# A change to a kernel

A Trainium2 kernel in raw Bass. Each change is traced through the code before it is run; then its result is given, and at the end why.

## The inputs

From the reference program:

~~~python
D_MODEL = 1024
BATCH = 1
SEQ = 512
DEPTH = 1
DEC_BATCH = 1
DEC_SEQ = 64
PAST_LEN = 256
CHUNK = 64
Q_BLOCK = 128
N_MEM = 256
FOX_HEADS = 8
FOX_HEAD_DIM = 64
FOX_WIDTH = FOX_HEADS * FOX_HEAD_DIM
MLA_HEADS = 8
MLA_NOPE_DIM = 64
MLA_ROPE_DIM = 32
MLA_V_DIM = 64
MLA_WIDTH = MLA_HEADS * MLA_V_DIM
MLA_Q_RANK = 384
MLA_KV_RANK = 256
MIX_WIDTH = FOX_WIDTH + MLA_WIDTH
MEM_HEADS = 4
MEM_HEAD_DIM = 128
MEM_WIDTH = MEM_HEADS * MEM_HEAD_DIM
D_FF = -(-8 * D_MODEL // (3 * 256)) * 256
ROPE_THETA = 10000.0
RMS_EPS = 1e-6
FORGET_BIAS_INIT = 3.0
FOX_SCALE = FOX_HEAD_DIM ** -0.5
MLA_SCALE = (MLA_NOPE_DIM + MLA_ROPE_DIM) ** -0.5
MEM_SCALE = MEM_HEAD_DIM ** -0.5
IN_SPLITS = (FOX_WIDTH, FOX_WIDTH, FOX_WIDTH, FOX_HEADS, MLA_Q_RANK, MLA_KV_RANK, MLA_ROPE_DIM)
IN_WIDTH = 3 * FOX_WIDTH + FOX_HEADS + MLA_Q_RANK + MLA_KV_RANK + MLA_ROPE_DIM
kernel_name = "hybrid_fox_mla_streaming_step"
~~~

The reference program's inputs, by name, type and shape:

~~~text
x_prompt: float32 [1, 512, 1024]
x_sample: float32 [1, 64, 1024]
mem_prompt: float32 [1, 256, 1024]
cache_fox_k: float32 [1, 1, 256, 8, 64]
cache_fox_v: float32 [1, 1, 256, 8, 64]
cache_fox_logf: float32 [1, 1, 256, 8]
cache_mla_ckv: float32 [1, 1, 256, 256]
cache_mla_kr: float32 [1, 1, 256, 32]
cache_mem_k: float32 [1, 1, 256, 4, 128]
cache_mem_v: float32 [1, 1, 256, 4, 128]
g_mix: float32 [1, 1024]
w_in: float32 [1, 1024, 2216]
b_f: float32 [1, 8]
g_cq: float32 [1, 384]
w_uq: float32 [1, 384, 768]
g_ckv: float32 [1, 256]
w_ukv: float32 [1, 256, 1024]
g_fox_out: float32 [1, 512]
g_mla_out: float32 [1, 512]
w_o: float32 [1, 1024, 1024]
g_mem_src: float32 [1, 1024]
w_mk: float32 [1, 1024, 512]
w_mv: float32 [1, 1024, 512]
g_mem: float32 [1, 1024]
w_mq: float32 [1, 1024, 512]
w_mo: float32 [1, 512, 1024]
g_ffn: float32 [1, 1024]
w_gate: float32 [1, 1024, 2816]
w_up: float32 [1, 1024, 2816]
w_down: float32 [1, 2816, 1024]
g_final: float32 [1024]
~~~

## The kernel

This version passes the check below. Parts that the changes do not touch are left out, as marked.

~~~python
from contextlib import ExitStack
import numpy as np
import concourse.bass as bass
from concourse import mybir
F32 = mybir.dt.float32
F32R = mybir.dt.float32r
BF16 = mybir.dt.bfloat16
ALU = mybir.AluOpType
ACT = mybir.ActivationFunctionType
AX = mybir.AxisListType.X
D = 1024
TP, TS = 512, 64
T = TP + TS
HT = T // 2
PAST = 256
NK = TP + PAST + TS
# ... lines 17 to 21 left out
KT = D // 128
FT = FF // 128
TT = 5
# ... lines 25 to 40 left out
Y_POOL = 2
# ... lines 42 to 59 left out
G_MIX, G_CQ, G_CKV, G_OUT, G_MEM, G_FFN, G_FIN, G_SRC, G_BF = 0, 8, 11, 13, 21, 29, 37, 45, 53
# ... lines 61 to 67 left out
def build(nc, i_, o_, cum_dram):
# ... lines 69 to 80 left out
    gains, c = place("gains", [128, 64], F32, c)
    small, c = place("small", [128, 96], F32, c)
    ones, c = place("ones", [128, 8], F32, c)
    rstd, c = place("rstd", [128, T], F32, c)
    sqbase = c
    sqacc, c = place("sqacc", [128, TT * 128], F32, c)
    tmpbase = c
    tmp2, c = place("tmp2", [128, 2, T], F32, c)
# ... lines 89 to 116 left out
    xb, _ = place("xb", [128, KT, T], F32, xbase)
# ... lines 118 to 173 left out
    hf, c2 = place("hf", [128, KT, T], F32, rbase + 4 * T * 4)
# ... lines 175 to 189 left out
    with ExitStack() as ctx:
        ps = ctx.enter_context(nc.psum_tensor("ps", [128, 8, 512], F32))
# ... lines 192 to 202 left out
        def need(eng, s, value, i=0, per=0):
            if isinstance(i, int):
                if value + per * i > 0:
                    eng.wait_ge(s, value + per * i)
            else:
                eng.wait_ge(s, i * per + value)
# ... lines 209 to 216 left out
        s_init, s_mask, s_zero = sem("s_init"), sem("s_mask"), sem("s_zero")
# ... lines 218 to 220 left out
        n_col, n_sd, n_rc, n_row, n_rs, s_rc2 = (sem("n_col"), sem("n_sd"), sem("n_rc"), sem("n_row"), sem("n_rs"),
                                                 sem("s_rc2"))
        r_x, r_sq, r_acc, r_hi, r_lo = sem("r_x"), sem("r_sq"), sem("r_acc"), sem("r_hi"), sem("r_lo")
# ... lines 224 to 252 left out
        s_gr, s_hf, s_silu, y_pool, s_hidhi, s_hidlo = (sem("s_gr"), sem("s_hf"), sem("s_silu"), sem("y_pool"), sem("s_hidhi"),
                                                     sem("s_hidlo"))
        w_load = [sem("w_load0"), sem("w_load1")]
        w_vec, w_copy, t_f, x_hf, s_dsc = sem("w_vec"), sem("w_copy"), sem("t_f"), sem("x_hf"), sem("s_dsc")
        s_y, s_yst, d_half = sem("s_y"), sem("s_yst"), sem("d_half")
        past = slice(T, NK)
# ... lines 259 to 283 left out
        x_low = slice(0, HT)
        x_high = slice(HT, T)
# ... lines 286 to 321 left out
        def low_done(eng, j, p):
            if j in W_POOL:
                reach(eng, g_lo, 4 + W_POOL[j], 3, p)
            elif p == (0, None):
# ... lines 326 to 357 left out
        def half_a(c):
            return slice(64 * (c % 2), 64 * (c % 2) + 64)
        def half_b(c):
            return slice(64 - 64 * (c % 2), 128 - 64 * (c % 2))
# ... lines 362 to 364 left out
        def _(pe):
# ... lines 366 to 370 left out
            def wide(pair, kn, w, x, first=True, last=True, k0=0, wait_k=None):
                for k in range(kn):
                    if wait_k is not None:
                        wait_k(k)
                    for half in range(2):
                        c = slice(half * HT, half * HT + HT)
# ... lines 377 to 390 left out
            pe.wait_ge(s_init, 1)
            for _ in range(WARM):
                nc.tensor.matmul(ps[0:64, 7, 0:64], sqacc[:, T:T + 64], sqacc[:, T:T + 64], start=True, stop=True)
            for b in range(4):
                for kk in range(2):
# ... lines 396 to 398 left out
                    elif k == 1 or kk == 0:
# ... lines 400 to 403 left out
                    for m, half in order:
# ... lines 405 to 408 left out
                            c = slice(half * HT, half * HT + HT)
# ... lines 410 to 418 left out
            pe.wait_ge(s_init, 1)
            pe.wait_ge(s_cqlo, 1)
            pe.wait_ge(s_cqsq, 1)
            columns(0, sqacc).then_inc(n_col, 1)
# ... lines 423 to 427 left out
            spread(rows2(0), small[:, S_RCM:S_RCM + 5], range(TT)).then_inc(n_row, 1)
# ... lines 429 to 431 left out
            pe.wait_ge(n_rs, 1)
# ... lines 433 to 436 left out
            for c in range(4):
# ... lines 438 to 446 left out
                if c == 0:
# ... lines 448 to 450 left out
                    columns(5, sqacc, at=5).then_inc(s_ccol, 1)
                elif c == 1:
# ... lines 453 to 456 left out
                elif c == 2:
# ... lines 458 to 465 left out
            def scores(s):
# ... lines 467 to 473 left out
                elif u == 0 and c >= H:
# ... lines 475 to 487 left out
                q = slice(128 * u, 128 * u + n)
                ks = slice(0, w) if u < 4 else slice(TP, NK)
# ... lines 490 to 495 left out
                if masked:
                    new = slice(w - n, w) if u < 4 else slice(0, TS)
# ... lines 498 to 500 left out
            def turn(s):
# ... lines 502 to 507 left out
                elif s % 2 == 0:
# ... lines 509 to 548 left out
            def head_part(i, bank, k0):
                b, half = B_QK + 3 + i // 2, i % 2
                c = slice(half * HT, half * HT + HT)
# ... lines 552 to 555 left out
            def filler(s):
# ... lines 557 to 568 left out
                for h, at in enumerate(UQ_AT):
                    if s in (at, at + 1):
# ... lines 571 to 573 left out
                        c = slice(half * HT, half * HT + HT)
# ... lines 575 to 594 left out
                for p, at in enumerate(RB_AT):
# ... lines 596 to 600 left out
                    elif s == at + 1:
                        mm = nc.tensor.transpose(ps[:, bank, 0:128], rb[:, 4, :, :].rearrange("p a b -> p (a b)"), ident[:, :])
                if s == FC_AT:
                    pe.wait_ge(s_oacc, 3)
                    mm = columns(bank, sqacc)
# ... lines 606 to 610 left out
                for m, at in enumerate(WO_AT):
                    if s in (at, at + 1):
# ... lines 613 to 615 left out
                        c = slice(half * HT, half * HT + HT)
# ... lines 617 to 627 left out
            for s in range(LAST):
# ... lines 629 to 641 left out
                elif s == 87:
# ... lines 643 to 645 left out
                elif s == 90:
                    pe.wait_ge(n_rc, 2)
                    spread(ps[:, 5, :], small[:, S_MRC:S_MRC + 2], range(2)).then_inc(n_row, 1)
                elif s == 91:
                    memory_keys(1)
                elif s == 93:
                    pe.wait_ge(s_oacc, 6)
                    pe.wait_ge(n_rs, 2)
                    columns(4, sqacc).then_inc(n_col, 1)
                elif s == 95:
# ... lines 656 to 659 left out
            spread(rows2(4), small[:, S_RCC:S_RCC + 5], range(TT)).then_inc(n_row, 1)
            def mixed(m):
# ... lines 662 to 665 left out
                elif m == 1:
                    pe.wait_ge(s_mkev, 2)
                elif m == 2:
                    pe.wait_ge(s_mkev, 4)
                else:
                    pe.wait_ge(r_acc, m - 3) if m > 3 else pe.wait_ge(r_sq, 1)
# ... lines 672 to 674 left out
            def memory_values(c):
                b = B_MV[c]
                pe.wait_ge(f_lo, b + 1)
                if c == 0:
                    pe.wait_ge(n_rs, 3)
# ... lines 680 to 692 left out
            def query(m, k0, k1, wait_k=None):
# ... lines 694 to 696 left out
                for k in range(k0, k1):
                    if wait_k is not None:
                        wait_k(k)
                    for half in range(2):
                        c = slice(half * HT, half * HT + HT)
# ... lines 702 to 705 left out
            pe.wait_ge(r_acc, 6)
            query(0, 0, 8, lambda k: pe.wait_ge(r_lo, k + 1))
            pe.wait_ge(r_acc, 7)
            columns(2, sqacc).then_inc(n_col, 1)
            memory_values(3)
            pe.wait_ge(n_rc, 4)
            spread(rows2(2), small[:, S_RCC:S_RCC + 5], range(TT)).then_inc(n_row, 1)
            pe.wait_ge(r_acc, 7)
            query(1, 0, 8)
            def mscores(s):
# ... lines 716 to 720 left out
                if s < 2:
                    pe.wait_ge(n_rs, 4)
                else:
                    pe.wait_ge(m_ex, s - 1)
                ks = slice(0, 256) if u < 4 else slice(256, 512)
                q = slice(128 * u, 128 * u + n)
                product(ps[0:n, 2 + s % 2, 0:256], (mqh[:, h, q], mql[:, h, q]), (kmh[:, h, ks], kml[:, h, ks]),
                        True, True).then_inc(m_qk, 1)
            def mturn(s):
# ... lines 730 to 734 left out
                elif s % 2 == 0:
# ... lines 736 to 742 left out
            def mvalues(h):
# ... lines 744 to 751 left out
                e = slice(128 * h, 128 * h + 128)
# ... lines 753 to 761 left out
            def memout(m, k0=0, k1=4):
                b, pair = B_MO + m // 2, PAIR_MO[m]
                if k0 == 0:
# ... lines 765 to 767 left out
                    elif m == 1:
                        pe.wait_ge(m_ex, 5 * MH)
                    elif m == 2:
                        pe.wait_ge(m_pta, 5 * MH // 2)
                        pe.wait_ge(m_ptv, 5 * MH // 2)
                    elif m > 3:
                        pe.wait_ge(r_x, 8 + m - 3)
                for k in range(k0, k1):
                    if m < 2:
                        pe.wait_ge(m_olo, k + 1)
                    for half in range(2):
                        c = slice(half * HT, half * HT + HT)
# ... lines 780 to 807 left out
            for c in range(4):
                pe.wait_ge(g_lo, c + 1)
                pe.wait_ge(r_x, 8 + (7, 6, 5, 8)[c])
                if c == 2:
                    pe.wait_ge(n_rs, 5)
                for k in range(KT):
                    if c == 0:
                        pe.wait_ge(r_lo, 8 + k + 1)
                    if c == 1 and k == 4:
# ... lines 817 to 820 left out
                        mm.then_inc(n_row, 1)
                    for half in range(2):
                        cc = slice(half * HT, half * HT + HT)
# ... lines 824 to 826 left out
                if c == 0:
                    pe.wait_ge(r_acc, 7 + 7)
                    pe.wait_ge(r_x, 8 + 8)
                    columns(7, sqacc, at=HT + 192).then_inc(n_col, 1)
            def seven(p):
                for j in range(7):
# ... lines 833 to 838 left out
                    elif j == 0:
                        reach(pe, w_copy, 2, 3, back(p))
                    elif j < 6:
# ... lines 842 to 856 left out
            def down_part(n, k0, k1):
# ... lines 858 to 860 left out
                for k in range(k0, k1):
# ... lines 862 to 864 left out
                    for half in range(2):
                        cc = slice(half * HT, half * HT + HT)
                        mm = product(ps[:, 4 * (m % 2) + 2 + half, 0:HT], [ffw(n, lo, DOWN_K[c], 128)[:, k, :] for lo in (0, 1)],
                                     [h_tile(t)[:, cc], hidlo[:, t, cc]], t == 0, t == FT - 1)
                if k1 == DOWN_K[c]:
                    mm.then_inc(g_used, 1)
            pe.wait_ge(w_vec, V_LAST + V_OVER[V_U3])
            for c in range(2):
                for k in range(0, DOWN_K[c], 2):
                    down_part(2 * c, k, k + 2)
                    down_part(2 * c + 1, k, k + 2)
            for n in range(4, 3 * KT - 3):
                m, c = DOWN[n]
                if m >= 2 and c == 0:
# ... lines 879 to 885 stand in the diff
                mm.then_inc(n_col, 1)
            def last_rows(half):
                pe.wait_ge(n_rc, 6 + half)
                for n in range(3):
                    at = S_LRC + 3 * half + n
                    mm = nc.tensor.transpose(ps[:, half, 96 * n:96 * n + 96], small[0:96, at:at + 1].to_broadcast([96, 128]),
                                             ident[0:96, 0:96])
                mm.then_inc(n_row, 1)
            pe.wait_ge(r_x, 16 + KT - 2)
            for half in range(2):
                cc = slice(half * HT, half * HT + HT)
                for c in range(3):
                    n, kn = 3 * (KT - 1) + c, DOWN_K[c]
                    if half == 0:
                        pe.wait_ge(g_lo, 4 + 3 * NW + n + 1)
                    for k in range(kn):
                        t = sum(DOWN_K[:c]) + k
                        mm = product(ps[:, 6 + half, 0:HT], [ffw(n, lo, kn, 128)[:, k, :] for lo in (0, 1)],
                                     [h_tile(t)[:, cc], hidlo[:, t, cc]], t == 0, t == FT - 1)
                        if half == 1 and t == 6:
                            last_columns(0)
                        elif half == 1 and t == 13:
                            last_rows(0)
                    if half == 1:
# ... lines 910 to 916 stand in the diff
                nc.tensor.matmul(ps[0:96, 5, n:n + 1], sqacc[:, at], ones[:, 0:1], start=True, stop=False)
                mm = nc.tensor.matmul(ps[0:96, 5, n:n + 1], tmp2[:, 0, at], ones[:, 0:1], start=False, stop=True)
            mm.then_inc(n_col, 1)
            last_rows(1)
            for n in range(3):
                at = S_LRC + 3 + n
                mm = nc.tensor.transpose(ps[:, 3, 96 * n:96 * n + 96], small[0:96, at:at + 1].to_broadcast([96, 128]), ident[0:96, 0:96])
            mm.then_inc(n_row, 1)
        @block.scalar
        def _(act):
            copy = ACT.Copy
            def activation(out, src, func=copy, **kw):
                return nc.scalar.activation(out, src, func, **kw)
            def split(b):
                act.wait_ge(f_load[b % 2], 16 * (b // 2 + 1))
                if b >= 3:
                    used(act, b - 3)
                n = BLOCK_COLS[b]
                activation(whi[:, b % 3, 0:n], wraw[:, b % 2, 0:n]).then_inc(f_hi, 1)
            eps = small[:, S_EPS:S_EPS + 1]
            def deviation(out, src, n):
                return activation(out, src, ACT.Sqrt, bias=eps, scale=1.0 / n)
# ... lines 939 to 941 left out
            for j in range(KT):
                c = slice(0, T)
                if j == 0:
                    act.wait_ge(z_x, 16)
                    activation(hhi[:, 0, 0:HT], xs[:, 0, 0:HT], scale=gains[:, G_MIX:G_MIX + 1]).then_inc(z_hi, 1)
                    c = slice(HT, T)
                act.wait_ge(s_x[j], 16)
                activation(hhi[:, j, c], xs[:, j, c], scale=gains[:, G_MIX + j:G_MIX + j + 1]).then_inc(s_hhi, 1)
                if j == 0:
                    act.wait_ge(f_load[0], 16)
                    activation(whi[:, 0, 384:768], wraw[:, 0, 384:768]).then_inc(f_hi, 1)
                if j in (1, 3):
                    split(1 + j // 2)
# ... lines 955 to 963 stand in the diff
            used(act, 3)
            activation(halves(cqhi[:, 1, :]), two(1), scale=gains[:, G_CQ + 1:G_CQ + 2]).then_inc(s_cqhi, 1)
            act.wait_ge(s_acc, 7)
            activation(halves(tmp2[:, 0, :]), two(1), ACT.Square).then_inc(s_cqsq, 1)
            split(5)
            act.wait_ge(n_col, 1)
            deviation(small[:, S_RCM:S_RCM + 5], ps[:, 0, 0:5], D).then_inc(n_sd, 1)
            used(act, B_CQ2)
            activation(halves(cqhi[:, 2, :]), two(3), scale=gains[:, G_CQ + 2:G_CQ + 3]).then_inc(s_cqhi, 1)
            activation(halves(tmp2[:, 1, :]), two(3), ACT.Square).then_inc(s_cqsq, 1)
            split(6)
            for j in range(2):
                used(act, B_CKV + j)
                activation(halves(ckvf[:, j, 0:T]), two((1, 3)[j])).then_inc(s_kvev, 1)
                if j == 0:
                    activation(halves(sqacc[:, 0:T]), two(1), ACT.Square).then_inc(s_kvsq, 1)
                    split(7)
                else:
                    act.wait_ge(s_cqacc, 1)
                    activation(halves(tmp2[:, 0, :]), two(3), ACT.Square).then_inc(s_kvsq, 1)
            split(8)
            split(9)
            act.wait_ge(s_lat, 1)
            activation(small[:, S_T10:S_T10 + 10], small[:, S_T10:S_T10 + 10], ACT.Sqrt, bias=eps).then_inc(s_lsd, 1)
            split(10)
            act.wait_ge(s_cv, 48)
            act.wait_ge(s_init, 2)
# ... lines 991 to 996 left out
            split(11)
# ... lines 998 to 1000 left out
            split(12)
            split(13)
# ... lines 1003 to 1024 left out
            split(14)
            key_hi(0)
            key_hi(1)
            split(15)
            def expo(s):
# ... lines 1030 to 1032 left out
                need(act, s_tr, s - 4)
# ... lines 1034 to 1048 left out
            def high(j):
                act.wait_ge(s_fev, nth(RB_AT[j] + 1) + 1)
                activation(hhi[:, j, :], out_of(j), scale=gains[:, G_OUT + j:G_OUT + j + 1]).then_inc(s_ohi, 1)
                if j == 0:
                    act.wait_ge(x_qlo, H)
                    act.wait_ge(x_qdup, H)
                    activation(sqacc[:, 0:T], out_of(j), ACT.Square).then_inc(s_osq, 1)
                elif j == 4:
                    act.wait_ge(s_fdone, nth(FC_AT) + 1)
                    activation(sqacc[:, 0:T], out_of(j), ACT.Square).then_inc(s_osq, 1)
                else:
# ... lines 1060 to 1063 left out
                    need(act, s_oacc, j - 2 if j < 4 else j - 3)
                    activation(tmp2[:, j % 2, :], out_of(j), ACT.Square).then_inc(s_osq, 1)
# ... lines 1066 to 1070 left out
            for s in range(LAST + 1):
# ... lines 1072 to 1098 left out
                if s in SPLIT_AT:
                    split(SPLIT_AT[s])
# ... lines 1101 to 1111 left out
                if s in (70, 71):
                    k = 4 * (s - 70)
                    act.wait_ge(s_qk, 70)
                    activation(msq[:, k:k + 4, :].rearrange("p a b -> p (a b)"), memf[:, k:k + 4, :].rearrange("p a b -> p (a b)"),
                               ACT.Square).then_inc(s_mmact, 1)
                if 74 <= s < 82:
                    k = s - 74
                    activation(memh[:, k, :], memf[:, k, :], scale=gains[:, G_SRC + k:G_SRC + k + 1]).then_inc(s_mmact, 1)
# ... lines 1120 to 1123 left out
            split(33)
            split(34)
            memory_key_hi(0)
            memory_key_hi(1)
            for m in range(8):
                act.wait_ge(r_x, m + 1)
                if m == 0:
                    activation(sqacc[:, 0:T], xa[:, 0, :], ACT.Square).then_inc(r_sq, 1)
                else:
                    need(act, r_acc, m - 2)
                    activation(two(PAIR_WOM[m]), halves(xa[:, m, :]), ACT.Square).then_inc(r_sq, 1)
                if m < 4:
                    activation(hhi[:, m, :], xa[:, m, :], scale=gains[:, G_MEM + m:G_MEM + m + 1]).then_inc(r_hi, 1)
                if m == 1:
                    split(35)
                    split(36)
                    memory_key_hi(2)
                elif m == 3:
                    split(37)
                    split(38)
                    memory_key_hi(3)
                elif m == 5:
                    split(39)
                    split(40)
            used(act, B_WOM[3])
            for m in range(4, 8):
                activation(hhi[:, m, :], xa[:, m, :], scale=gains[:, G_MEM + m:G_MEM + m + 1]).then_inc(r_hi, 1)
            split(41)
            split(42)
            act.wait_ge(n_col, 4)
            deviation(small[:, S_COL:S_COL + 5], ps[:, 2, 0:5], D).then_inc(n_sd, 1)
            split(43)
# ... lines 1156 to 1158 left out
            for t in range(2):
                activation(vmf[:, t, :], ps[:, 4 + t, :], scale=small[:, S_MRC + t:S_MRC + t + 1]).then_inc(s_mvev, 1)
            split(44)
            act.wait_ge(s_mqev, 2)
            activation(mqh[:, 1, :], mqf[:, 1, :]).then_inc(s_mqhi, 1)
            for s in range(5 * MH + 5):
# ... lines 1165 to 1171 left out
                if s < 5 * MH:
                    n = tok(u)
                    act.wait_ge(m_mx, s + 1)
                    need(act, m_tr, s - 4)
                    at = S_SUM + 10 * (h % 2) + 2 * u
                    activation(mprobs[0:n, u, :], ps[0:n, 2 + s % 2, 0:256], ACT.Exp,
                               bias=small[0:n, S_NMAX + u:S_NMAX + u + 1], accum_out=small[0:n, at:at + 1]).then_inc(m_ex, 1)
                if s in (1, 6, 21):
                    split(45 + s // 6 - s // 12)
                if s in (7, 12):
                    m = 2 + s // 12
                    act.wait_ge(s_mqev, m + 1)
                    activation(mqh[:, m, :], mqf[:, m, :]).then_inc(s_mqhi, 1)
                if s in (9, 14, 19, 24):
                    h = s // 5 - 1
                    act.wait_ge(m_pv, h + 1)
                    activation(mohi[:, h, :], rows2(6)).then_inc(m_ohi, 1)
# ... lines 1189 to 1194 stand in the diff
                    activation(sqacc[:, 0:T], xb[:, 0, :], ACT.Square).then_inc(r_sq, 1)
                else:
                    need(act, r_acc, 7 + m - 2)
                    activation(tmp2[:, m % 2, :], xb[:, m, :], ACT.Square).then_inc(r_sq, 1)
                activation(hhi[:, m, :], xb[:, m, :], scale=gains[:, G_FFN + m:G_FFN + m + 1]).then_inc(r_hi, 1)
# ... lines 1200 to 1217 stand in the diff
            def op_high(j, p):
                raw = w_raw(p)
                if p == (0, None):
                    act.wait_ge(g_used, (1, 1, 2, 2, 3, 3, 4)[j])
                else:
                    reach(act, g_used, 4 + j + 1, 7, back(p))
                if j in (0, 1, 5):
                    act.wait_ge(w_load[p[0] % 2], 32 * (p[0] // 2 + 1)) if p[1] is None else \
                        act.wait_ge(w_load[p[0] % 2], p[1] * 32 + 32 * (p[0] // 2 + 1))
                    src = raw[:, 1, 512:1024] if j == 5 else raw[:, 0, 512 * j:512 * j + 512]
                else:
                    n = W_SUM[j]
# ... lines 1230 to 1247 left out
            def gate_silu(q):
# ... lines 1249 to 1252 left out
                activation(tmp2[:, 0, :], tmp2[:, 0, :], ACT.Silu).then_inc(w_copy, 2 if q[1] is None else 1)
            def early_silu(t):
                act.wait_ge(s_gr, t + 1)
                activation(tmp2[:, 0, :], tmp2[:, 0, :], ACT.Silu).then_inc(s_silu, 1)
# ... lines 1257 to 1308 left out
                hid_high(t)
            down_part(3)
            for t in range(12, 21):
                hid_high(t)
            act.wait_ge(w_vec, V_LAST + 9)
            hid_high(21)
            for m in range(KT):
                for c in range(3):
                    n = 3 * m + c + 4
                    if n < KT * len(DOWN_K):
                        down_part(n)
                if m == KT - 2:
# ... lines 1321 to 1332 stand in the diff
                           bias=small[0:96, S_EPS:S_EPS + 1], scale=1.0 / D).then_inc(n_sd, 1)
            act.wait_ge(n_row, 8)
            activation(pp[:, 0, :], ps[:, 3, 0:HT]).then_inc(n_rs, 1)
        @block.vector
        def _(dve):
            v = nc.vector
            def gain(g, j):
                return gains[:, g + j:g + j + 1]
            v.memset(ones[:, :], 1.0)
            v.memset(small[:, 1:96], 1.0)
            v.memset(sqacc[:, T:TT * 128], 1.0)
            v.memset(sq2[:, T:TT * 128], 1.0)
            v.memset(probs[0:TS, P_AT[4] + 320:P_AT[4] + 384], 0.0)
            v.memset(small[:, S_EPS:S_EPS + 1], EPS).then_inc(s_init, 1)
            def add_square(j):
                dve.wait_ge(s_sq, j + 1)
                need(dve, s_acc, j - 1)
                v.tensor_tensor(sqacc[:, 0:T], sqacc[:, 0:T], tmp2[:, j % 2, :], ALU.add).then_inc(s_acc, 1)
# ... lines 1351 to 1356 left out
            for j in range(KT):
                c = slice(0 if j else HT, T)
# ... lines 1359 to 1364 left out
            v.memset(vst[64:128, 6, :], 0.0).then_inc(s_init, 1)
# ... lines 1366 to 1370 left out
            def cq_add(j):
                dve.wait_ge(s_cqsq, j + 1)
                need(dve, s_cqacc, j - 1)
                v.tensor_tensor(sq2[:, 0:T], sq2[:, 0:T], tmp2[:, j - 1, :], ALU.add).then_inc(s_cqacc, 1)
# ... lines 1375 to 1387 left out
            dve.wait_ge(n_row, 1)
            v.tensor_copy(rstd[:, :], rows2(0)).then_inc(n_rs, 1)
            dve.wait_ge(n_rs, 1)
            ta, tb = vst[64:96, 0:2, 0:HT], vst[64:96, 2:4, 0:HT]
            za, zb = tabk[0:8, :], ncum[:, 0:T]
            v.tensor_tensor(halves(za), two(2)[0:8], halves(rstd[0:8, :]), ALU.mult).then_inc(s_f, 1)
            v.tensor_tensor(tabk[64:128, :], tabk[64:128, :], rstd[64:128, :], ALU.mult).then_inc(s_kr, 1)
            dve.wait_ge(s_f, 1)
            v.tensor_scalar(za, za, gains[0:8, G_BF:G_BF + 1], None, ALU.add).then_inc(s_kr, 1)
# ... lines 1397 to 1407 left out
            v.tensor_tensor(sqacc[:, 0:T], sqacc[:, 0:T], tmp2[:, 0, :], ALU.add).then_inc(s_kvacc, 1)
# ... lines 1409 to 1428 left out
            v.tensor_tensor_scan(ncum[:, 0:TP], one.to_broadcast([8, TP]), lfk[:, 0:TP], 0.0, ALU.mult, ALU.subtract)\
                .then_inc(s_ncum, 1)
            dve.wait_ge(s_ncum, 1)
            v.tensor_tensor_scan(ncum[:, TP:T], one.to_broadcast([8, TS]), lfk[:, TP:T], ncum[:, NK - 1:NK],
# ... lines 1433 to 1470 left out
            for i in range(3):
                p, pair = i // 2, PAIR_QK[i]
                used(dve, B_QK + i)
                if i % 2 == 0:
# ... lines 1475 to 1477 left out
                    v.scalar_tensor_tensor(halves(qt[:, :]), two(pair), FOX_SCALE, halves(rstd[:, :]), ALU.mult, ALU.mult)\
# ... lines 1479 to 1482 left out
                else:
                    v.tensor_tensor(halves(kt[:, 0:T]), two(pair), halves(rstd[:, :]), ALU.mult).then_inc(s_qkev, 1)
# ... lines 1485 to 1491 left out
            def maxima(s):
# ... lines 1493 to 1495 left out
                need(dve, s_ex, s - 4)
# ... lines 1497 to 1510 left out
            def evicted(s):
# ... lines 1512 to 1514 left out
                if s in QK_AT:
                    i = QK_AT.index(s)
                    p, c = (i + 6) // 4, slice(i % 2 * HT, i % 2 * HT + HT)
                    if i % 4 >= 2:
                        dve.wait_ge(x_qlo, 2 * p)
                        dve.wait_ge(x_qdup, 2 * p)
                        v.scalar_tensor_tensor(qt[:, c], ps[:, bank, 0:HT], FOX_SCALE, rstd[:, c], ALU.mult, ALU.mult)\
                            .then_inc(s_fev, 1)
                    else:
# ... lines 1524 to 1526 left out
                        v.tensor_tensor(kt[:, c], ps[:, bank, 0:HT], rstd[:, c], ALU.mult).then_inc(s_fev, 1)
                for h, at in enumerate(UQ_AT):
                    if s in (at, at + 1):
# ... lines 1530 to 1532 left out
                        c = slice(half * HT, half * HT + HT)
# ... lines 1534 to 1550 left out
                for p, at in enumerate(RB_AT):
                    if s in (at, at + 1):
                        c = slice(0, TP) if s == at else slice(TP, T)
# ... lines 1554 to 1558 left out
                if s in (FR_AT, FR_AT + 1):
                    c = slice(0, TP) if s == FR_AT else slice(TP, T)
                    v.tensor_copy(rstd[:, c], ps[:, bank, 0:c.stop - c.start]).then_inc(s_fev, 1)
                for m, at in enumerate(WO_AT):
                    if s in (at, at + 1):
                        half = s - at
                        c = slice(half * HT, half * HT + HT)
# ... lines 1566 to 1569 left out
                        v.tensor_tensor(evt[:, c], ps[:, bank, 0:HT], rstd[:, c], ALU.mult).then_inc(s_fev, 1)
# ... lines 1571 to 1580 left out
            for s in range(LAST + 1):
# ... lines 1582 to 1589 left out
                if s % 10 == 0 and 10 <= s <= 80:
                    p = s // 10 - 1
                    dve.wait_ge(s_ex, 10 * p + 10)
                    need(dve, s_rb, p - 1)
# ... lines 1594 to 1613 left out
                if s == 91:
                    dve.wait_ge(n_row, 2)
                    v.tensor_copy(rmem[:, :], ps[:, 5, 0:NM]).then_inc(n_rs, 1)
                if s in (92, 93):
                    dve.wait_ge(n_rs, 2)
# ... lines 1619 to 1622 left out
                if s in (72, 73, 76):
# ... lines 1624 to 1626 left out
                    need(dve, s_mmacc, k)
# ... lines 1628 to 1633 left out
            dve.wait_ge(n_row, 3)
            dve.wait_ge(s_xa1, 16)
            v.tensor_copy(rstd[:, :], rows2(4)).then_inc(n_rs, 1)
            memory_key(2)
            dve.wait_ge(n_rs, 3)
# ... lines 1639 to 1642 left out
            def square_sum(m, at, count, source=None):
                dve.wait_ge(r_sq, at + m + 1)
                need(dve, r_acc, count + m - 1)
                v.tensor_tensor(halves(sqacc[:, 0:T]), halves(sqacc[:, 0:T]), source or halves(tmp2[:, m % 2, :]), ALU.add)\
                    .then_inc(r_acc, 1)
            for m in range(8):
# ... lines 1649 to 1652 left out
                if m > 0:
                    dve.wait_ge(r_x, m)
                v.tensor_tensor(two(PAIR_WOM[m]), two(PAIR_WOM[m]), halves(rstd[:, :]), ALU.mult).then_inc(s_wmt, 1)
                dve.wait_ge(s_wmt, m + 1)
                v.tensor_tensor(halves(xa[:, m, :]), halves(xa[:, m, :]), two(PAIR_WOM[m]), ALU.add).then_inc(r_x, 1)
# ... lines 1658 to 1661 left out
                if m >= 2:
                    square_sum(m - 1, 0, 0, two(PAIR_WOM[m - 1]))
            square_sum(7, 0, 0, two(PAIR_WOM[7]))
            for m in range(4, 8):
                low2(m)
            def norm_rows(nth_, bank):
                dve.wait_ge(n_sd, nth_)
                v.reciprocal(small[:, S_RCC:S_RCC + 5], small[:, S_COL:S_COL + 5]).then_inc(n_rc, 1)
                dve.wait_ge(n_row, nth_)
                v.tensor_copy(rstd[:, :], rows2(bank)).then_inc(n_rs, 1)
                dve.wait_ge(n_rs, nth_)
            norm_rows(4, 2)
            def query(h):
                used(dve, B_MQ[h])
                v.scalar_tensor_tensor(halves(mqf[:, h, :]), two(PAIR_MQ[h]), MEM_SCALE, halves(rstd[:, :]), ALU.mult, ALU.mult)\
# ... lines 1677 to 1683 left out
            for s in range(5 * MH + 6):
                h, u = s // 5, s % 5
                if s < 5 * MH:
                    n = tok(u)
                    dve.wait_ge(m_qk, s + 1)
                    need(dve, m_ex, s - 4)
# ... lines 1690 to 1711 left out
                    h = s // 5 - 2
                    dve.wait_ge(m_ohi, h + 1)
                    v.tensor_tensor(molo[:, h, :], rows2(6), f(mohi[:, h, :]), ALU.subtract).then_inc(m_olo, 1)
            def low3(m):
                dve.wait_ge(r_hi, 8 + m + 1)
                v.scalar_tensor_tensor(hlo[:, m, :], xb[:, m, :], gain(G_FFN, m), f(hhi[:, m, :]),
                                       ALU.mult, ALU.subtract).then_inc(r_lo, 1)
            for m in range(8):
                if m % 2:
                    used(dve, B_MO + m // 2)
                else:
                    dve.wait_ge(s_gdone, 7 + m // 2)
# ... lines 1724 to 1732 stand in the diff
                if n in (2, 4):
                    dve.wait_ge(t_f, n - 1 if n == 2 else 2)
                v.tensor_tensor(tf[:, n - 1, :, :], a, b, ALU.subtract).then_inc(t_f, 1)
            def t_rest(n):
                dve.wait_ge(r_hi, 16 + n + 1)
                v.tensor_tensor(t_lo[n], tf[:, T_OF[n] - 1, :, :], f(t_hi[n]), ALU.subtract).then_inc(r_lo, 1)
            gt, ut = tmp2[:, 0, :], tmp2[:, 1, :]
            def early_gate(t):
                dve.wait_ge(g_used, 2 * t + 1)
                v.tensor_tensor(halves(gt), two(2 * t), halves(rstd[:, :]), ALU.mult).then_inc(s_gr, 1)
            def early_hidden(t):
                dve.wait_ge(g_used, 2 * t + 2)
# ... lines 1745 to 1757 left out
                    a21 = p_a21
                v.tensor_tensor(first_sum(p), a21, a22, ALU.add).then_inc(w_vec, 1)
                sums_done(dve, 0, p)
                v.tensor_tensor(ss[:, 1, :], first_sum(p), a11, ALU.subtract).then_inc(w_vec, 1)
                sums_done(dve, 1, p)
                v.tensor_tensor(ss[:, 2, :], a12, ss[:, 1, :], ALU.subtract).then_inc(w_vec, 1)
                v.tensor_tensor(ss[:, 3, :], a11, a21, ALU.subtract).then_inc(w_vec, 1)
            def op_rest(j, p):
                reach(dve, g_hi, 4 + j + 1, 7, p)
                src = first_sum(p) if j == 4 else ss[:, W_SUM[j], :]
                v.tensor_tensor(w_operand(1, j), src, f(w_operand(0, j)), ALU.subtract).then_inc(w_vec, 1)
            first = (0, None)
# ... lines 1770 to 1778 stand in the diff
            t_sum(1, hf[:, 0:4, x_high], hf[:, 0:4, x_low])
            t_sum(2, hf[:, 4:8, x_high], tf[:, 0, :, :])
            t_sum(3, hf[:, 4:8, x_high], hf[:, 0:4, x_high])
            t_sum(4, hf[:, 4:8, x_low], tf[:, 1, :, :])
            op_rest(2, first)
            t_rest(0)
            op_rest(3, first)
            t_rest(1)
            early_gate(1)
            t_rest(2)
            op_rest(4, first)
# ... lines 1790 to 1796 stand in the diff
                else:
                    reach(dve, w_vec, V_0 - V_N + step, V_N, p)
            def gate_low(p, q):
                reach(dve, w_copy, 2, 3, q)
                reach(dve, g_used, 4 + 2, 7, q)
                reach(dve, w_vec, V_0 - V_N, V_N, p)
                v.tensor_tensor(gt[:, x_low], ps[:, 1, 0:HT], pp[:, 0, :], ALU.add).then_inc(w_vec, 1)
            def second(p, q):
                reach(dve, g_used, 4 + 3, 7, q)
                v.tensor_tensor(pp[:, 1, :], ps[:, 2, 0:HT], pp[:, 0, :], ALU.add).then_inc(w_vec, 1)
            def third(p, q):
                reach(dve, g_used, 4 + 4, 7, q)
# ... lines 1809 to 1821 left out
            def hidden(p, q):
# ... lines 1823 to 1826 left out
                v.tensor_tensor(gt, gt, rstd[:, :], ALU.mult).then_inc(w_vec, 1)
# ... lines 1828 to 1856 left out
            third(over, last)
            hid_rest(2)
            up_high(over, last)
            hid_rest(3)
            up_low(over, last)
            hidden(over, last)
            for t in range(5, FT):
                hid_rest(t)
            def residual(m, count, cols, src, scale):
                v.tensor_tensor(scale(ut[:, cols]), src, scale(rstd[:, cols]), ALU.mult).then_inc(s_dsc, 1)
                dve.wait_ge(s_dsc, count + 1)
                v.tensor_tensor(xb[:, m, cols], xb[:, m, cols], ut[:, cols], ALU.add).then_inc(r_x, 1)
# ... lines 1869 to 1881 stand in the diff
                    .then_inc(n_rc, 1)
            def outputs(half, tiles):
                cc = slice(half * HT, half * HT + HT)
                dve.wait_ge(n_row, 6 + half)
                for j in tiles:
                    v.scalar_tensor_tensor(xb[:, j, cc], xb[:, j, cc], gain(G_FIN, j), ps[:, half, 0:HT], ALU.mult, ALU.mult)\
                        .then_inc(s_y, 1)
            dve.wait_ge(d_half, 1)
            residual(KT - 1, KT - 1, x_low, ps[:, 6, 0:HT], lambda a: a)
            squares(KT - 1, x_low)
            reciprocals(0)
            outputs(0, range(4))
# ... lines 1894 to 1897 left out
            outputs(1, range(Y_POOL, 8))
        @block.gpsimd
        def _(pool):
# ... lines 1901 to 1935 left out
            def key_lo(c):
# ... lines 1937 to 1939 left out
                elif c in (0, 2):
# ... lines 1941 to 1956 left out
            for s in range(LAST + 1):
# ... lines 1958 to 1987 left out
                if s - 1 in HIGH_AT and s not in (HIGH_AT[0] + 1, HIGH_AT[4] + 1):
                    j = HIGH_AT.index(s - 1)
                    pool.wait_ge(s_osq, j + 1)
                    need(pool, s_oacc, j - 1 if j < 4 else j - 2)
                    g.tensor_tensor(sqacc[:, 0:T], sqacc[:, 0:T], tmp2[:, j % 2, :], ALU.add).then_inc(s_oacc, 1)
# ... lines 1993 to 1998 left out
                rest(b)
            memory_key_lo(0)
            memory_key_lo(1)
            rest(39)
            rest(40)
            memory_key_lo(2)
            memory_key_lo(3)
            rest(41)
            rest(42)
            for b in range(43, 49):
                rest(b)
            def remainder(c):
# ... lines 2011 to 2030 stand in the diff
                src = raw[:, 1, 512:1024] if j == 5 else raw[:, 0, 512 * j:512 * j + 512]
                g.tensor_tensor(w_operand(1, j), src, f(w_operand(0, j)), ALU.subtract).then_inc(g_lo, 1)
            def step(p):
                for j in W_POOL:
                    op_low(j, p)
            step((0, None))
            with pool.Fori(0, NW // 2 - 1) as i:
                for e in range(2):
                    step((1 + e, i))
            step((NW - 1, None))
            for n in range(KT * len(DOWN_K)):
                w = DOWN_W[n]
# ... lines 2043 to 2045 left out
            for j in range(Y_POOL):
                pool.wait_ge(r_sq, 16 + j + 1)
                g.tensor_scalar(xb[:, j, x_high], xb[:, j, x_high], gains[:, G_FIN + j:G_FIN + j + 1], None, ALU.mult).then_inc(y_pool, 1)
            pool.wait_ge(n_rs, 6)
            pool.wait_ge(y_pool, Y_POOL)
            for j in range(Y_POOL):
                g.tensor_tensor(xb[:, j, x_high], xb[:, j, x_high], pp[:, 0, :], ALU.mult).then_inc(y_pool, 1)
        @block.sync
        def _(sp):
            def load(b):
                need(sp, f_lo, b - 1)
# ... lines 2057 to 2062 left out
            sp.dma_start(gains[:, :], i_["consts"][:, C_GAIN:C_GAIN + 64]).then_inc(s_gain, 16)
# ... lines 2064 to 2080 left out
            sp.wait_ge(s_init, 2)
# ... lines 2082 to 2093 left out
            sp.dma_start(o_["kr"], krf[64:96, 0:T]).then_inc(s_out, 16)
# ... lines 2095 to 2097 left out
            sp.dma_start(o_["logf"], lfk[:, 0:T]).then_inc(s_out, 16)
            sp.wait_ge(s_kvn, 2)
            sp.dma_start(o_["ckv"].rearrange("p (k n) -> p k n", k=2), ckvf[:, :, 0:T]).then_inc(s_kvst, 16)
# ... lines 2101 to 2104 left out
            sp.dma_start(o_["fox_v"].rearrange("p (k n) -> p k n", k=TT)[:, 0:4, :], vst[:, 0:4, :]).then_inc(s_vst, 16)
            sp.dma_start(o_["fox_v"].rearrange("p (k n) -> p k n", k=TT)[0:TS, 4, :], vst[0:TS, 4, :]).then_inc(s_vst, 16)
# ... lines 2107 to 2114 left out
            def new_keys(p, ready, count):
                sp.wait_ge(ready, count)
                sp.dma_start(o_["fox_k"][:, T * p:T * p + T], kt[:, 0:T]).then_inc(s_kst[p], 16)
# ... lines 2118 to 2166 left out
            sp.dma_start(o_["mem_k"].rearrange("p (k n) -> p k n", k=MH), kmf[:, :, 0:NM]).then_inc(s_mkst, 16)
# ... lines 2168 to 2170 left out
            sp.dma_start(o_["mem_v"].rearrange("p (k n) -> p k n", k=2), vmf[:, 0:2, :]).then_inc(s_mvst, 16)
# ... lines 2172 to 2189 left out
            sp.wait_ge(r_x, 8 + 8)
            pair_load((0, None))
            sp.wait_ge(g_lo, 4)
            pair_load((1, None))
            with sp.Fori(0, NW // 2 - 1) as i:
                for e in range(2):
                    reach(sp, g_lo, 4 + 3, 3, (e, i))
                    pair_load((2 + e, i))
            cut = 0
            for n in range(KT * len(DOWN_K)):
                w = DOWN_W[n]
                if n in (0, 2):
                    sp.wait_ge(g_lo, 4 + 3 * (NW - 1 + n // 2))
                elif n >= 4:
                    sp.wait_ge(g_lo, 4 + 3 * NW + n - 3)
# ... lines 2205 to 2221 stand in the diff
                sp.wait_ge(s_kst[p], 16)
            sp.wait_ge(s_mkst, 16)
            sp.wait_ge(s_mvst, 16)
            sp.wait_ge(s_out, 32)
            sp.wait_ge(s_yst, 32 * KT)
def constants():
    c = np.zeros((128, C_END), np.float32)
    r = np.arange(128)
    c[:, C_ID:C_ID + 128] = np.eye(128, dtype=np.float32)
    c[:, C_MASK:C_MASK + 128] = np.where(r[None, :] <= r[:, None], 0.0, MASKED)
    c[:, C_MASK + 128:C_MASK + 256] = np.where(r[None, :] // 64 <= r[:, None] // 64, 0.0, MASKED)
    half = RD // 2
    inv = np.float32(10000.0) ** (-np.arange(half, dtype=np.float32) / np.float32(half))
    pos = np.concatenate([np.arange(TP), PAST + np.arange(TS)]).astype(np.float32)
    ang = pos[:, None] * inv[None, :]
    cos, sin = np.cos(ang).astype(np.float32), np.sin(ang).astype(np.float32)
    both = np.concatenate([cos, cos, -sin, sin], 1).T
    c[0:64, C_TABQ:C_TABQ + T] = np.float32(MLA_SCALE)
    c[64:128, C_TABQ:C_TABQ + T] = both * np.float32(MLA_SCALE)
    c[64:128, C_TABK:C_TABK + T] = both
# ... lines 2242 to 2280 left out
def answers(get):
    def tokens(a, k):
        return np.ascontiguousarray(a.reshape(128, k, T).transpose(2, 1, 0).reshape(T, k * 128))
    def split(a, *tail):
        return a[0:TP].reshape((1, 1, TP) + tail), a[TP:T].reshape((1, 1, TS) + tail)
    y = tokens(get("y"), KT)
    pk, sk = split(tokens(get("fox_k"), 4), H, HD)
    v = get("fox_v").reshape(128, TT, 512).transpose(1, 0, 2).reshape(TT * 128, 512)
    pv, sv = split(v, H, HD)
    pf, sf = split(np.ascontiguousarray(get("logf").T), H)
    pc, sc = split(tokens(get("ckv"), 2), KVR)
    pr, sr = split(np.ascontiguousarray(get("kr").T), RD)
    mk = get("mem_k").reshape(128, MH, NM).transpose(2, 1, 0).reshape(1, 1, NM, MH, MD)
    mv = get("mem_v").reshape(128, 2, 512).transpose(1, 0, 2).reshape(1, 1, NM, MH, MD)
    return (y[0:TP].reshape(1, TP, D), y[TP:T].reshape(1, TS, D), pk, pv, pf, pc, pr, mk, mv, sk, sv, sf, sc, sr)
def layout(x_prompt, x_sample, mem_prompt, cache_fox_k, cache_fox_v, cache_fox_logf, cache_mla_ckv, cache_mla_kr,
# ... lines 2297 to 2301 left out
    for at, gain in ((G_MIX, g_mix), (G_CQ, g_cq), (G_CKV, g_ckv), (G_OUT, g_fox_out), (G_OUT + 4, g_mla_out), (G_MEM, g_mem),
                     (G_FFN, g_ffn), (G_FIN, g_final), (G_SRC, g_mem_src)):
# ... lines 2304 to 2306 left out
    x = np.concatenate([flat2(x_prompt, TP), flat2(x_sample, TS)], 0)
# ... lines 2308 to 2324 left out
OUTS = dict(y=(128, KT * T), fox_k=(128, 4 * T), fox_v=(128, TT * 512), logf=(H, T), ckv=(128, 2 * T), kr=(RD, T),
            mem_k=(128, MH * NM), mem_v=(128, 2 * 512))
def kernel(x_prompt, x_sample, mem_prompt, cache_fox_k, cache_fox_v, cache_fox_logf, cache_mla_ckv, cache_mla_kr,
# ... lines 2328 to 2336 left out
    o_ = {k: nc.dram_tensor("out_" + k, shape, F32, kind="ExternalOutput").ap() for k, shape in OUTS.items()}
    cum = nc.dram_tensor("gate_sums", (H, 3, NK), F32, kind="Internal").ap()
    build(nc, i_, o_, cum)
    r = run_bass_kernel_spmd(nc, [ins], core_ids=[0]).results[0]
    return answers(lambda k: r["out_" + k])
~~~

## The check

Each version is built for the chip and then run in the instruction-level simulator with its race detector on. The run must end, and the outputs must be finite and agree with the reference within bounds. A version can fail by a data race, a semaphore race, a deadlock, NaN or inf, wrong values, a read of memory that it has not written, or a refusal by the build. The simulator fills memory that was never written with NaN and refuses most reads of bytes that still belong to an earlier tile.

## Change 1, to the kernel above

~~~diff
--- before.py
+++ after.py
@@ -879,7 +879,7 @@
                     pe.wait_ge(r_x, 16 + m - 1)
                 down_part(n, 0, DOWN_K[c])
             def last_columns(half):
-                pe.wait_ge(r_acc, 14 + 8 + half)
+                pe.wait_ge(r_acc, 13 + 8 + half)
                 for n in range(3):
                     at = half * HT + 96 * n
                     mm = nc.tensor.matmul(ps[0:96, 4 + half, n:n + 1], sqacc[:, at:at + 96], ones[:, 0:1], start=True, stop=True)
@@ -910,7 +910,7 @@
                         mm.then_inc(g_used, 1)
                 if half == 0:
                     mm.then_inc(d_half, 1)
-            pe.wait_ge(r_acc, 14 + 7)
+            pe.wait_ge(r_acc, 13 + 7)
             pe.wait_ge(r_sq, 16 + KT + 1)
             for n in range(3):
                 at = slice(HT + 96 * n, HT + 96 * n + 96)
@@ -955,9 +955,8 @@
             for j in range(KT):
                 need(act, s_acc, j - 2)
                 activation(tmp2[:, j % 2, :] if j else sqacc[:, 0:T], xs[:, j, :], ACT.Square).then_inc(s_sq, 1)
-                if j == 2:
-                    split(3)
-            split(4)
+                if j in (2, 4):
+                    split(3 + j // 4)
             act.wait_ge(s_gdone, 2)
             activation(halves(cqhi[:, 0, :]), two(0), scale=gains[:, G_CQ:G_CQ + 1]).then_inc(s_cqhi, 1)
             activation(halves(sq2[:, 0:T]), two(0), ACT.Square).then_inc(s_cqsq, 1)
@@ -1189,6 +1188,8 @@
             def part(c):
                 act.wait_ge(g_load[c % 2], 16 * (c // 2 + 1))
                 activation(ffw(c, 0, 1, WB)[:, 0, :], wraw[:, c % 2, :]).then_inc(g_hi, 1)
+            def gained(m):
+                activation(hf[:, m, :], xb[:, m, :], scale=gains[:, G_FFN + m:G_FFN + m + 1]).then_inc(x_hf, 1)
             for m in range(8):
                 act.wait_ge(r_x, 8 + m + 1)
                 if m == 0:
@@ -1200,18 +1201,28 @@
                 if m == 1:
                     split(48)
                 elif m == 2:
+                    for n in range(3):
+                        gained(n)
                     act.wait_ge(s_out, 32)
                     part(0)
                 elif m == 4:
                     used(act, 46)
                     part(1)
+                elif m == 5:
+                    for n in range(3, 6):
+                        gained(n)
                 elif m == 6:
                     used(act, 47)
                     part(2)
+            gained(6)
+            gained(7)
             used(act, 48)
             part(3)
             act.wait_ge(n_col, 5)
             deviation(small[:, S_COL:S_COL + 5], ps[:, 7, HT + 192:HT + 197], D).then_inc(n_sd, 1)
+            act.wait_ge(n_row, 5)
+            activation(rstd[:, 0:TP].rearrange("p (a b) -> p a b", a=4), ps[:, 4:8, HT:HT + 128])
+            activation(rstd[:, TP:T], ps[:, 7, HT + 128:HT + 192]).then_inc(n_rs, 1)
             def t_high(n):
                 act.wait_ge(t_f, T_OF[n])
                 activation(t_hi[n], tf[:, T_OF[n] - 1, :, :]).then_inc(r_hi, 1)
@@ -1321,12 +1332,13 @@
                     activation(small[0:96, S_LSD:S_LSD + 1], small[0:96, S_EPS:S_EPS + 1], ACT.Sqrt)
                 if m < KT - 1:
                     act.wait_ge(r_x, 16 + m + 1)
-                    need(act, r_acc, 14 + m)
-                    activation(tmp2[:, 0, :], xb[:, m, :], ACT.Square).then_inc(r_sq, 1)
+                    if m > 1:
+                        act.wait_ge(r_acc, 13 + m)
+                    activation(tmp2[:, 0, :] if m else sqacc[:, 0:T], xb[:, m, :], ACT.Square).then_inc(r_sq, 1)
             for half in range(2):
                 cc = slice(half * HT, half * HT + HT)
                 act.wait_ge(r_x, 16 + KT + half)
-                act.wait_ge(r_acc, 14 + KT - 1)
+                act.wait_ge(r_acc, 13 + KT - 1)
                 activation(tmp2[:, 0, cc], xb[:, KT - 1, cc], ACT.Square).then_inc(r_sq, 1)
                 act.wait_ge(n_col, 6 + half)
                 activation(small[0:96, S_LSD + 3 * half:S_LSD + 3 * half + 3], ps[0:96, 4 + half, 0:3], ACT.Sqrt,
@@ -1724,9 +1736,10 @@
                 v.tensor_tensor(halves(xb[:, m, :]), two(PAIR_MO[m]), halves(xa[:, m, :]), ALU.add).then_inc(r_x, 1)
                 if m >= 1:
                     low3(m - 1)
-                if m >= 2:
+                if 2 <= m < 7:
                     square_sum(m - 1, 8, 7)
             low3(7)
+            square_sum(6, 8, 7)
             square_sum(7, 8, 7)
             def t_sum(n, a, b):
                 dve.wait_ge(x_hf, KT)
@@ -1770,9 +1783,6 @@
             dve.wait_ge(n_sd, 5)
             v.reciprocal(small[:, S_RCC:S_RCC + 5], small[:, S_COL:S_COL + 5]).then_inc(n_rc, 1)
             weight_sums(first)
-            dve.wait_ge(n_row, 5)
-            v.tensor_copy(rstd[:, 0:TP].rearrange("p (a b) -> p a b", a=4), ps[:, 4:8, HT:HT + 128])
-            v.tensor_copy(rstd[:, TP:T], ps[:, 7, HT + 128:HT + 192]).then_inc(n_rs, 1)
             dve.wait_ge(n_rs, 5)
             early_gate(0)
             early_hidden(0)
@@ -1790,7 +1800,6 @@
             early_hidden(1)
             t_rest(3)
             op_rest(6, first)
-            v.memset(sqacc[:, 0:T], 0.0).then_inc(s_init, 1)
             def own(p, step):
                 if p == (NW, None):
                     dve.wait_ge(w_vec, V_LAST + V_OVER[step])
@@ -1869,13 +1878,15 @@
             def squares(count, cols):
                 dve.wait_ge(r_x, 16 + count + 1)
                 dve.wait_ge(r_sq, 16 + count + 1)
-                dve.wait_ge(s_init, 3)
-                need(dve, r_acc, 14 + count)
+                dve.wait_ge(r_acc, 13 + count)
                 v.tensor_tensor(sqacc[:, cols], sqacc[:, cols], tmp2[:, 0, cols], ALU.add).then_inc(r_acc, 1)
             for m in range(KT - 1):
                 dve.wait_ge(g_used, 4 + 7 * NW + (5 + m if m < 2 else 3 * m + 3))
                 residual(m, m, slice(0, T), two(2 * (m % 2) + 1), halves)
-                squares(m, slice(0, T))
+                if m:
+                    squares(m, slice(0, T))
+                else:
+                    dve.wait_ge(r_x, 16 + 1)
             def reciprocals(half):
                 dve.wait_ge(n_sd, 6 + half)
                 v.reciprocal(small[0:96, S_LRC + 3 * half:S_LRC + 3 * half + 3], small[0:96, S_LSD + 3 * half:S_LSD + 3 * half + 3])\
@@ -2011,20 +2022,8 @@
                 pool.wait_ge(g_hi, c + 1)
                 g.tensor_tensor(ffw(c, 1, 1, WB)[:, 0, :], wraw[:, c % 2, :], f(ffw(c, 0, 1, WB)[:, 0, :]), ALU.subtract)\
                     .then_inc(g_lo, 1)
-            def gained(m):
-                pool.wait_ge(r_x, 8 + m + 1)
-                g.tensor_scalar(hf[:, m, :], xb[:, m, :], gains[:, G_FFN + m:G_FFN + m + 1], None, ALU.mult).then_inc(x_hf, 1)
-            for m in range(3):
-                gained(m)
-            remainder(0)
-            gained(3)
-            gained(4)
-            remainder(1)
-            gained(5)
-            gained(6)
-            remainder(2)
-            gained(7)
-            remainder(3)
+            for c in range(4):
+                remainder(c)
             def op_low(j, p):
                 raw = w_raw(p)
                 reach(pool, g_hi, 4 + j + 1, 7, p)
@@ -2205,17 +2204,18 @@
                 sp.dma_start((wraw2, wraw)[n % 4 // 2][:, n % 2, 0:w], i_["w_down"][:, cut:cut + w])\
                     .then_inc((w_load[0], g_load[0], w_load[1], g_load[1])[n % 4], 16)
                 cut += w
+            y_tiles = o_["y"].rearrange("p (k n) -> p k n", k=KT)
             def y_store(j, at):
                 sp.dma_start(o_["y"][:, T * j + at:T * j + at + HT], xb[:, j, at:at + HT]).then_inc(s_yst, 16)
             for j in range(KT):
                 sp.wait_ge(s_y, j + 1)
                 y_store(j, 0)
-            for j in (2, 3, 4, 0, 5, 6, 1, 7):
+            for j in (2, 4, 0, 6):
                 if j < Y_POOL:
-                    sp.wait_ge(y_pool, Y_POOL + j + 1)
-                else:
-                    sp.wait_ge(s_y, KT + j - Y_POOL + 1)
-                y_store(j, HT)
+                    sp.wait_ge(y_pool, Y_POOL + j + 2)
+                else:
+                    sp.wait_ge(s_y, KT + j - Y_POOL + 2)
+                sp.dma_start(y_tiles[:, j:j + 2, HT:T], xb[:, j:j + 2, HT:T]).then_inc(s_yst, 16)
             sp.wait_ge(s_kvst, 16)
             sp.wait_ge(s_vst, 32)
             for p in range(4):
~~~

### Trace

**Step 1. Hunks in order.**
- PE `last_columns` waits `r_acc` at 13+8+half. The tail wait becomes 13+7.
- ACT start: `split(4)` moves from after the square loop to j == 4.
- ACT gets `gained(m)`, which writes `hf` from `xb` and increments `x_hf`, called at m == 2, m == 5 and after the loop.
- ACT takes the two `rstd` copies from PSUM banks 4 to 7, with `n_row` 5 and `n_rs`.
- ACT final squares: m == 0 writes `sqacc[:, 0:T]` and the rest write `tmp2[:, 0]`. `r_acc` waits drop by one.
- DVE: `square_sum(6)` moves behind `low3(7)`. The `rstd` copies and the `sqacc` memset go. `squares(0)` is replaced by a wait on `r_x` 17.
- Pool: `gained` is removed and four `remainder` calls remain.
- SP: the upper halves of `y` go out in four two-tile DMAs instead of eight, on `s_yst`.

**Step 2. r_acc at the end.** The FFN norm leaves 7+7 = 14. `squares` now runs for m = 1..6, giving 15..20, and `squares(KT - 1, x_low)` gives 21. `last_columns(0)` waits for 21, and the tail wait of 20 is met by m = 6. In `squares`, count 1 waits for 14 and count 7 for 20. On ACT, m = 2 waits for 15, meaning that `squares(1)` has read `tmp2[:, 0]`; m = 6 waits for 19, and the halves wait for 20. These agree.

**Step 3. Is the first square in sqacc ordered?** ACT writes it after `r_x` 17. The last reader printed before it is `columns(7, sqacc, ...)`, closed for ACT by `act.wait_ge(n_col, 5)`. DVE's first add waits `r_sq` 18, which covers both the m = 0 and m = 1 squares. The removed `s_init` 3 had its only printed wait in `squares`, also removed. For m = 1 ACT writes `tmp2[:, 0]` with no `r_acc` wait, but `r_x` 18 follows DVE's last `gt` work, and no square was put in `tmp2[:, 0]` for m = 0.

**Step 4. The removed squares(0) carried waits.** `residual(1)` overwrites `ut`, which the add of `residual(0)` reads. The new `dve.wait_ge(r_x, 16 + 1)` keeps that order.

**Step 5. square_sum order.** Trips m = 2..6 run sums 1..5, giving `r_acc` 8+... up to 12; 6 and 7 then give 13 and 14. ACT at m = 7 needs 7+7-2 = 12, produced by `square_sum(5)` at m = 6. `low3(7)` needs `r_hi` 16 from ACT m = 7, and that does not need 13. No cycle results.

**Step 6. rstd on ACT.** DVE's `reciprocal` needs `n_sd` 5, which ACT posts just before. PE posts `n_row` 5 in c == 1, and ACT then copies. The operands are fp32 PSUM reads into SBUF, which ScalarE may do. PE stops at c == 2 on `pe.wait_ge(n_rs, 5)`, and DVE waits `n_rs` 5 before `early_gate(0)`. Only the second copy increments; the Trainium skill describes the ScalarE queue as strict FIFO, and both copies precede the increment there. That page also warns that relaxed ordering on one engine does not by itself make data visible on VectorE, so the first copy rests on in-order completion. Earlier readers of `rstd` are DVE queries that precede `r_x` 16 on DVE's queue, and ACT has waited for `r_x` 16.

**Step 7. gained on ACT.** At m == 2 it handles tiles 0..2, with `r_x` 11 seen. At m == 5 it handles 3..5, with `r_x` 14 seen. 6 and 7 come after `r_x` 16. `x_hf` totals 8, as `dve.wait_ge(x_hf, KT)` asks. What lay under `hf` beforehand, and whether Pool's `rest(48)` protected it, depends on omitted lines and remains open. `remainder(c)` keeps its `g_hi` wait, so Pool's chain with `part(c)` still advances.

**Step 8. split(4) earlier.** It waits `f_load[0]` 48 and block 1 used. All `hhi` tiles were issued in the preceding ACT loop. Whether DVE's low-part loop waits on late `s_sq` values is in the omitted lines 1359 to 1364, so this is not settled.

**Step 9. The grouped stores, by number.** For j = 2 the wait is `s_y` 8+2-2+2 = 10, so tiles 2 and 3 of the upper half are done. j = 4 waits 12 and j = 6 waits 14, which is the total of 8+6. j = 0 waits `y_pool` 4, and Pool posts 2+2 = 4. Tiles 0..7 are each stored once. Source `xb[:, j:j + 2, HT:T]` and destination `y_tiles[:, j:j + 2, HT:T]` are both [128, 2, 288] with partitions in dim 0, so the shapes match.

**Step 10. Does the completion count follow?** Each `dma_start` posts `.then_inc(s_yst, 16)` whatever its size. The lower halves give 8 × 16 = 128. The upper halves formerly gave 8 × 16 = 128, a total of 256. They now give 4 × 16 = 64, a total of 192. The unchanged last line of the SP block is `sp.wait_ge(s_yst, 32 * KT)`, with KT = 1024 // 128 = 8, so it asks for 256. The diff hunk ends before it and does not touch it. The old total equalled 256 exactly, leaving no sign of another incrementer, and nothing after these stores in SP posts more. Could a DMA split into two pieces post 32? No: the Trainium skill's DMA page gives 16 as the full count for one DMA, however many engines carry it. The wait is short by 64 and can never be met.

**Step 11. Weighing.** The shortage at `s_yst` (192 against 256) holds on every schedule. The open places, old contents under `hf` and the earlier `split(4)`, are only possible faults; the second would also be a hang. The arithmetic of `r_acc`, `r_sq`, `n_rs` and `x_hf` closes. The forecast is that all data is computed and SP then waits for ever on the output store semaphore.

Verdict before the run: it deadlocks (chance of passing: 2 in 100).

### Result

The version deadlocked.

~~~text
DeadlockException: Deadlock detected!
simulate(): machine quiescent with 5 timeline(s) still parked — deadlock:
  The program has branches, so an instruction said to be still to come may never run.
  Core 0: SP is stuck at I-9198 (UnconditionalBranch): s_yst (Sem253) is 192 and must be >= 256. Everything found on this core that adds to it has run; SP I-9183 (DMACopy, kernel.py:2218) is the last in program order.
  Core 0: PE is stuck at I-9202 (EventSemaphore, just after kernel.py:923): barrier_Pool_Activation_PE_DVE_SP_release (Sem97) is 0 and must be >= 1. PL I-9209 (EventSemaphore) would add 4, but comes 1 instruction after I-9208, where PL is stuck.
  Core 0: PL is stuck at I-9208 (EventSemaphore, just after kernel.py:2051): barrier_Pool_Activation_PE_DVE_SP_gather (Sem96) is 3 and must be >= 4. SP I-9205 (Drain) would add 1, but comes 1 instruction after I-9198, where SP is stuck.
  Core 0: ACT is stuck at I-9200 (EventSemaphore, just after kernel.py:929): barrier_Pool_Activation_PE_DVE_SP_release (Sem97) is 0 and must be >= 1. PL I-9209 (EventSemaphore) would add 4, but comes 1 instruction after I-9208, where PL is stuck.
  Core 0: DVE is stuck at I-9204 (EventSemaphore, just after kernel.py:1898): barrier_Pool_Activation_PE_DVE_SP_release (Sem97) is 0 and must be >= 1. PL I-9209 (EventSemaphore) would add 4, but comes 1 instruction after I-9208, where PL is stuck.
~~~

## Trying a fix

Step 10 found it: SP stays parked because `s_yst` is 192 and must be >= 256, that is 8 + 4 stores of 16 against `32 * KT`. The repair has to supply the new total, 24 * KT = 192, in that last wait; the grouped stores stay.

~~~diff
--- before.py
+++ after.py
@@ -2224,5 +2224,5 @@
             sp.wait_ge(s_mvst, 16)
             sp.wait_ge(s_out, 32)
-            sp.wait_ge(s_yst, 32 * KT)
+            sp.wait_ge(s_yst, 24 * KT)
 def constants():
     c = np.zeros((128, C_END), np.float32)
~~~

The wait now asks for 192, exactly what the eight lower and four paired upper stores post, so it still covers every output store. In the failing run the other four engines were parked only at the closing barrier, so no other deadlock hides behind this one. The race detector raised nothing before the stall, which speaks for the moved squares, copies and `hf` writes; wrong values remain possible, since outputs were never compared. Chance of passing: 90 in 100.

The patched version passed the check.

The run confirms the new count: the patched version ends and its outputs agree with the reference; it was not run on a chip. The patch cures the fault, because the wait now asks for the 192 that the stores post; SP still waits for all twelve output stores, and the patch gives up neither an overlap nor a part of the change. No other printed line waits on `s_yst`. The other hunks passed only together, so none is proven alone.

## Why change 1 failed

The rule comes from the code and from the DMA page of the Trainium skill: a DMA with `.then_inc(s_yst, 16)` adds 16 in all, whatever its size or engine count. A wait for every store must therefore ask for 16 times the number of DMAs issued, not the number of tiles moved.

Before the change each tile went out in two DMAs, so `32 * KT` was exact.

The hang-debugging page names unsatisfiable semaphore waits as a usual cause of kernel hangs, so the failing version would hang on a chip too.

The trace in hindsight. Step 10 decided it, and steps 2, 5 and 9 hold on a recount. Step 6 credits one page with two statements that stand apart: the strict FIFO queue of ScalarE is on the PSUM and TensorE pages, and the warning about same-engine data visibility is on the VectorE page.

Three places rested on left-out lines or an assumption. Step 7 left the old bytes under `hf` open, and step 8 left the earlier `split(4)` open. Step 6 let the first `rstd` copy, which has no increment, rest on in-order completion. The patched version keeps all three and passed, so the check objects to none of them; this settles nothing about the chip.

To carry over. When several DMAs are merged into fewer, recount for every wait on their semaphore the increments that can reach it, here 16 for each `dma_start`, the unmerged ones included. Compare that total with what the wait asks for, also for a final wait that lies outside the diff.
